# A change to a kernel

A Trainium2 kernel in raw Bass. Each change is traced through the code before it is run; then its result is given, and at the end why.

## The inputs

From the reference program:

~~~python
D_MODEL = 1024
BATCH = 1
SEQ = 256
DEPTH = 2
PLE_DIM = 256
N_EVEN = (DEPTH + 1) // 2
N_ODD = DEPTH // 2
SSD_HEADS = 16
SSD_HEAD_DIM = 64
SSD_INNER = SSD_HEADS * SSD_HEAD_DIM
SSD_GROUPS = 2
SSD_HPG = SSD_HEADS // SSD_GROUPS
SSD_STATE = 128
SSD_CONV = 4
SSD_CHUNK = 128
SSD_XBC = SSD_INNER + 2 * SSD_GROUPS * SSD_STATE
SC_DIM = 1024
SC_CONV = 3
MIX_IN = SSD_INNER + SSD_XBC + SSD_HEADS + 3 * SC_DIM
MIX_OUT = SSD_INNER + SC_DIM
ATTN_HEADS = 16
ATTN_KV_HEADS = 4
ATTN_GROUP = ATTN_HEADS // ATTN_KV_HEADS
ATTN_HEAD_DIM = 64
WINDOW = 128
ATTN_BLOCK = 128
QKV_DIM = (ATTN_HEADS + 2 * ATTN_KV_HEADS) * ATTN_HEAD_DIM
D_FF = ((8 * D_MODEL + 3 * 256 - 1) // (3 * 256)) * 256
ALPHA = (2 * DEPTH) ** 0.25
BETA = (8 * DEPTH) ** -0.25
LN_EPS = 1e-5
RMS_EPS = 1e-5
DEPTH_2 = 1
CHUNK = 64
D_MIX = D_MODEL
HEAD_DIM = 64
D_RWKV = D_MIX // 2
D_SB = D_MIX - D_RWKV
H_RWKV = D_RWKV // HEAD_DIM
H_SB = D_SB // HEAD_DIM
DECAY_LORA = 64
ICLR_LORA = 64
VRES_LORA = 32
def setup_inputs(seed=0):
    out = dict(first_inputs(seed))
    for name, value in second_inputs(seed + 1).items():
        if name != "x":
            out[name + "_2"] = value
    for name, value in third_inputs(seed + 2).items():
        if name != "x":
            out[name + "_3"] = value
    return out
def setup_inputs(seed=0):
    import zlib
    import numpy as np
    out = dict(_drawn_inputs(seed))
    spreads = {}
    factors = {'ssd_conv_b': 6.449,
     'ssd_d': 3.119,
     'ssd_norm_w': 8.0,
     'b_qkv': 5.614,
     'attn_sinks': 8.0,
     'b_o': 3.273,
     'b_ple_gate': 6.59,
     'norm1_g_2': 5.566,
     'norm2_g_2': 18.833,
     'decay_up_2': 4.528,
     'iclr_a0_2': 7.187,
     'k_k_2': 53.048,
     'k_a_2': 3.154,
     'lnx_w_2': 64.0,
     'lnx_b_2': 64.0,
     'q_norm_g_2': 33.081,
     'k_norm_g_2': 45.304,
     'sb_out_g_2': 54.048,
     'router_b_2': 53.896,
     'exp_b1_2': 41.088,
     'exp_b2_2': 64.0,
     'b_ada_3': 4.96,
     'g_pre_3': 3.423,
     'g_post_3': 37.76,
     'g_q_lat_3': 24.439,
     'g_kv_lat_3': 16.622,
     'b_merge_3': 64.0}
    for name, (base, spread) in spreads.items():
        noise = np.random.default_rng([zlib.crc32(name.encode()), seed]).standard_normal(out[name].shape)
        drawn = base * np.exp(spread * noise) if base else spread * noise
        out[name] = jnp.asarray(drawn.astype(out[name].dtype))
    for name, factor in factors.items():
        out[name] = (out[name] * factor).astype(out[name].dtype)
    return out
~~~

## The kernel

This version passes the check below. Parts that the changes do not touch are left out, as marked.

~~~python
import numpy as np
from contextlib import ExitStack
import concourse.bass as bass
from concourse import mybir
F32 = mybir.dt.float32
I32 = mybir.dt.int32
BF16 = mybir.dt.bfloat16
U32 = mybir.dt.uint32
ALU = mybir.AluOpType
ACT = mybir.ActivationFunctionType
AX = mybir.AxisListType.X
P = 128
TOK = 256
NB = TOK // P
D = 1024
DT = D // P
DEPTH = 2
PANEL = 256
# ... lines 19 to 29 left out
HD = 64
# ... lines 31 to 36 left out
RMS_EPS = 1e-6
# ... lines 38 to 55 left out
    at, out = 0, {}
# ... lines 57 to 75 left out
        half = width // 2
# ... lines 77 to 93 left out
    return np.concatenate([np.asarray(m[n], np.float32).reshape(P, w) for n, w in MATRICES], axis=1)
# ... lines 95 to 109 left out
class Signal:
    def __init__(self, sem):
        self.sem, self.base, self.raised = sem, 0, 0
    def at(self, n):
        return self.base + n
# ... lines 115 to 119 left out
    def close(self, n):
        self.base += n
class Core:
    def __init__(self, nc, a, ctx):
# ... lines 124 to 130 left out
        self.ps = ctx.enter_context(nc.psum_tensor("ps", [P, 8, 512], F32))
        self.panel_loaded = [self.counter(f"panel_loaded{s}") for s in range(RING)]
        self.panel_used = self.counter("panel_used")
        self.first_done = self.counter("first_tile_done")
        self.act_evac = self.counter("act_evac")
        self.dve_evac = self.counter("dve_evac")
        self.const_loaded = self.counter("const_loaded")
        self.chain = {e: self.counter(f"{e}_chain") for e in ("pe", "act", "dve", "pool")}
        self.sem_a, self.sem_b, self.sem_c, self.sem_d, self.sem_e = (
            self.counter(n) for n in ("stage_in", "stage_mid", "stage_exp", "stage_mul", "stage_out"))
        self.sem_f, self.sem_g, self.sem_h = self.counter("stage_aux"), self.counter("stage_aux2"), self.counter("stage_end")
        self.shared = [self.counter(f"layer_signal{i}") for i in range(64)]
        self.junk = self.sb("junk", [P, 1])
        self.rstd, self.gain = self.sb("norm_rstd", [P, TOK]), self.sb("norm_gain", [P, DT])
# ... lines 145 to 150 left out
    def sb(self, name, shape, dt=F32):
        return self.ctx.enter_context(self.nc.sbuf_tensor(name, shape, dt))
# ... lines 153 to 155 left out
        at, n = self.v_at[name]
        return self.vec[0:parts, at + i:at + i + 1]
    def vs(self, name):
        at, n = self.v_at[name]
        return self.vec[:, at:at + n]
    def m(self, name, i=0, w=None):
        at, n = self.m_at[name]
        w = w or min(n, P)
        return self.mat[:, at + i * w:at + i * w + w]
# ... lines 165 to 168 left out
    def link(self, which, eng):
        sig = self.chain[which]
        def link(ins):
            sig.base += 1
            ins.then_inc(sig.sem, 1)
            eng.wait_ge(sig.sem, sig.base)
        return link
def next_panel(core, pe):
    i = core.turn
    slot = core.slot_of(i)
# ... lines 179 to 181 left out
def issue_panels(core, sp, upto):
    while core.issued < min(upto, len(core.stream)):
        i = core.issued
        name, j, k0, kn = core.stream[i]
        slot = core.slot_of(i)
# ... lines 187 to 189 left out
        sp.dma_start(core.ring[:, slot, 0:kn * PANEL], w).then_inc(core.panel_loaded[slot].sem, 16)
        core.issued += 1
class NormTail:
    def __init__(self, core, out, src, gain, shift):
        self.core, self.out, self.src, self.gain, self.shift_of = core, out, src, gain, shift
        self.scaled, self.ready = core.sem_g, core.sem_h
    def sums(self, pe):
# ... lines 197 to 199 left out
    def root(self, dve):
        pass
    def scale(self, dve):
# ... lines 203 to 205 left out
    def shift(self, act):
# ... lines 207 to 209 left out
    def wait(self, pe, k):
        pe.wait_ge(self.ready.sem, self.ready.at(k + 1))
    def close(self):
        self.scaled.close(DT)
        self.ready.close(DT)
# ... lines 215 to 223 left out
class Woven:
    def __init__(self, programs):
        self.waiting = [[program, 0] for program in programs]
        self.slot = 0
# ... lines 228 to 232 left out
    def rest(self):
        while any(entry[1] is not None for entry in self.waiting):
            self.advance()
class Weave:
    def __init__(self, pe=(), act=(), dve=(), pool=()):
# ... lines 238 to 244 stand in the diff
    sources, hooks = {p[0]: p[1] for p in parts}, {p[0]: p[2] for p in parts if len(p) > 2}
    mine = []
    i = core.used
    while i < len(core.stream) and (core.stream[i][0] in sources or core.stream[i][0].startswith("ada")):
        mine.append(i)
        i += 1
    assert mine, name
    own = [i for i in mine if core.stream[i][0] in sources]
    kt = {n: max([core.stream[i][2] + core.stream[i][3] for i in own if core.stream[i][0] == n]) for n in sources}
    pairs = list(dict.fromkeys(core.stream[i][0:2] for i in own))
# ... lines 255 to 267 left out
    bank_of, reused, user = {}, {}, {}
# ... lines 269 to 276 left out
    core.wait_tile = wait_tile
    def wait_product(eng, i):
        n = unit_of[last_panel[i // 2]]
        if i % 2 == 0:
            eng.wait_ge(core.first_done.sem, core.first_done.at(n + 1))
        else:
            eng.wait_ge(core.panel_used.sem, core.panel_used.at(last_panel[i // 2] + 1))
    core.wait_product = wait_product
    core.bank_of_tile = lambda i: bank_of[unit_of[last_panel[i // 2]], i % 2]
    def wait_bank(pe, n, c):
        if reused[n, c] is not None:
            n, c = reused[n, c]
            q, i = units[n]
            if fast[q]:
                pe.wait_ge(seven.combined.sem, seven.combined.at(fast_panels.index(i) + 1))
            else:
                wait_tile(pe, 2 * q + c)
    with core.block() as block:
# ... lines 295 to 300 left out
        def _(pe):
# ... lines 302 to 304 left out
            for i in own:
                panel, j, k0, kn = core.stream[i]
                turn, w = next_panel(core, pe)
                assert turn == i, (turn, i)
                last = k0 + kn == kt[panel]
# ... lines 310 to 312 left out
                if fast[q]:
                    half, f = kn // 2, fast_panels.index(i)
                    for product in seven.ORDER:
# ... lines 316 to 319 left out
                        seven.wait(pe, product, f, panel, j, k0)
# ... lines 321 to 343 left out
                for c in range(0 if fast[q] or both else 2):
# ... lines 345 to 347 left out
                    if raw is not None and t < raw.COUNT:
                        for m, k in enumerate(raw.ORDER):
                            raw.before(pe, t, m)
                            mm = pe.matmul(core.ps[:, bank_of[n, c], 0:raw.WIDTH], w[:, k * PANEL + c * P:k * PANEL + c * P + P], raw.moving(k),
                                           start=(m == 0), stop=(m == DT - 1))
                    for k in range(kn if raw is None or t >= raw.COUNT else 0):
                        if raw is not None and t == raw.COUNT:
                            raw.wait(pe, k)
                        if source is not None and i == mine[0] and c == 0:
# ... lines 357 to 364 stand in the diff
                        mm.then_inc(core.first_done.sem, 1)
                    if last:
                        woven.advance()
            woven.rest()
            assert core.turn > mine[-1]
        def evacuations(eng, which):
            link = core.link(which, eng)
            if raw is not None:
                {"act": raw.scalar, "dve": raw.vector}[which](eng)
            woven = weave.on(which, eng)
            for i, (e, take, after) in enumerate(tiles):
                q, c = i // 2, i % 2
                n = unit_of[last_panel[q]]
                if fast[q] and c == 0:
                    for panel in [panel for panel in own if pair_of[panel] == q]:
# ... lines 380 to 390 left out
                        eng.wait_ge(core.panel_used.sem, core.panel_used.at(panel + 1))
# ... lines 392 to 394 left out
                if e == which:
                    if fast[q]:
                        f = fast_panels.index(last_panel[q])
                        eng.wait_ge(seven.combined.sem, seven.combined.at(f + 1))
                        part = seven.tile(f, c)
                    else:
                        wait_product(eng, i)
                        part = core.ps[:, bank_of[n, c], 0:TOK]
                    take(eng, part).then_inc(evac[which].sem, 1)
# ... lines 404 to 438 left out
    core.used = mine[-1] + 1
# ... lines 440 to 446 left out
class SevenProducts:
# ... lines 448 to 453 left out
    def __init__(self, core, s, parts, signals):
        def sb(name, shape):
            return s.enter_context(core.nc.sbuf_tensor("seven_" + name, shape, F32))
        self.core, self.names, self.groups = core, tuple(parts), {}
        self.first_pair, self.moving_of, self.keepers = {}, {}, {}
        for name, (first, moving, keeper, groups) in parts.items():
# ... lines 460 to 463 left out
        self.stage, self.part = sb("stage", [P, 2, 2 * TOK]), sb("part", [P, 3 * P])
        self.second = sb("second", [P, P])
        self.summed, self.turned, self.copied, self.combined = signals
# ... lines 467 to 470 left out
    def wait(self, pe, product, f, name, j, k0):
        if product in self.SUMMED:
            pe.wait_ge(self.summed.sem, self.summed.at(4 * f + self.SUMMED[product]))
        if product in self.TURNED and j == self.first_pair[name]:
            pe.wait_ge(self.turned.sem, self.turned.at(4 * self.groups[name, k0] + self.TURNED[product]))
# ... lines 476 to 479 left out
        at = tile[0] * PANEL + tile[1] * P
# ... lines 481 to 486 left out
    def sums(self, pool, f, i, fast_panels):
        core, summed = self.core, self.summed
        slot, kn = core.slot_of(i), core.stream[i][3]
# ... lines 490 to 517 left out
    def combine_first(self, dve, link, n, one):
        part = self.part
# ... lines 520 to 526 left out
    def keep(self, dve, link, n, panel):
        name, j, k0, _ = panel
        dve.wait_ge(self.combined.sem, self.combined.at(n + 1))
        link(self.keepers[name](dve, j, k0, self.stage[:, n % 2, :].rearrange("p (t n) -> p t n", n=TOK)))
    def close(self, panels):
        self.summed.close(4 * panels)
        self.turned.close(4 * len(self.groups))
        self.copied.close(panels)
        self.combined.close(panels)
# ... lines 536 to 539 left out
        slot = 0
# ... lines 541 to 544 left out
def bcast(ap, shape):
    return ap.to_broadcast(shape)
def copy_tiles(core, dst, eng="act", func=None, bias=None, scale=1.0):
    def take(m):
        if eng == "dve":
            return lambda e, ps: e.tensor_copy(dst(m), ps)
        if bias is None:
            return lambda e, ps: e.activation(dst(m), ps, func or ACT.Copy, scale=scale)
        return lambda e, ps: e.activation(dst(m), ps, func or ACT.Identity, bias=bias(m), scale=scale)
    return take
class Loaded:
    def __init__(self, sig):
        self.sig = sig
    def wait(self, pe, k):
        if k == 0:
            pe.wait_ge(self.sig.sem, self.sig.at(16))
    def sums(self, pe):
# ... lines 562 to 564 left out
    def shift(self, act):
        pass
    def root(self, dve):
        pass
    def scale(self, dve):
        pass
    def close(self):
        pass
class RmsNorm(NormTail):
    def __init__(self, core, out, g, scale, shift):
        gs = core.gain
        super().__init__(core, out, core.x, lambda k: gs[:, k:k + 1], lambda k: shift[:, k:k + 1])
        self.g, self.one_less = g, scale
        self.squared, self.var, self.rooted, self.summed, self.inverse = core.sem_a, core.sem_b, core.sem_c, core.sem_d, core.sem_e
    def sums(self, pe):
        core = self.core
# ... lines 581 to 585 left out
        core = self.core
# ... lines 587 to 592 left out
        core = self.core
# ... lines 594 to 599 left out
    def close(self):
        super().close()
        self.squared.close(DT)
        for sig in (self.var, self.rooted, self.summed, self.inverse):
            sig.close(1)
def ssd_layer(core, run, s):
    nc, ps = core.nc, core.ps
    ident = core.m("ident")
    def sb(name, shape):
        return s.enter_context(nc.sbuf_tensor(name, shape, F32))
# ... lines 610 to 615 left out
    parts, part_of = (s.enter_context(nc.sbuf_tensor(name, [3 * 32, w], BF16)) for name, w in (("acs_parts", TOK), ("acs_select", 32)))
# ... lines 617 to 619 left out
    xd, sq, rstd = xbc, z, seg
# ... lines 621 to 627 left out
    def conv(link, dve, dst, src, w, n, bias=None):
# ... lines 629 to 636 left out
    tiles = []
    for t in range(XBC_T):
        def take(e, p_, t=t):
            if t >= 2:
                e.wait_ge(conv_done.sem, conv_done.at(t - 1))
            return e.activation(xbp[:, t % 2, 4:4 + TOK], p_, ACT.Copy)
# ... lines 643 to 648 left out
        def take(e, p_, t=t):
            e.wait_ge(core.act_evac.sem, core.act_evac.at(C0 + t + 1))
            return e.tensor_tensor(scp[:, t, 4:4 + TOK], scp[:, t, 4:4 + TOK], p_, ALU.mult)
        def after(e, link, wait_tile, t=t):
# ... lines 653 to 656 left out
        def take(e, p_, t=t):
            return e.tensor_tensor(y_sc[:, t, :], y_sc[:, t, :], p_, ALU.mult)
# ... lines 659 to 681 left out
        link = core.link("act", act)
# ... lines 683 to 703 left out
        link(dve.scalar_tensor_tensor(out=dt[:, :], in0=dt[:, :], scalar=0.0, in1=ab[:, :], op0=ALU.max, op1=ALU.add))
        link(dve.tensor_scalar(ab[:, :], dt[:, :], acc[:, 0:1], -1.0, ALU.mult, ALU.mult))
        for c in range(NB):
            link(dve.tensor_tensor_scan(acs[:, c * P:c * P + P], core.m("ones")[0:16, :],
                                        ab[:, c * P:c * P + P], 0.0, ALU.mult, ALU.add))
# ... lines 709 to 740 left out
        for n, src in enumerate([dt[:, 0:P], dt[:, P:2 * P], acs[:, 0:P], acs[:, P:2 * P], dte[:, :]]):
# ... lines 742 to 786 left out
        for part in range(3):
# ... lines 788 to 822 left out
        link = core.link("dve", dve)
# ... lines 824 to 913 left out
    def close():
        for sig, n in ((acs_split, 1), (x_loaded, 16), (dtw_loaded, 16), (vec_loaded, 16), (mat_loaded, 16), (core.sem_e, 1)):
            sig.close(n)
        for sig, n in zip(core.shared, (1, 1, 1, XBC_T, 3, 1, 1, NB, NB, 1, 1, 1, 1, 1, *(SSD_HEADS,) * 5, DT, DT, DT, 1, 1, 1, DT, 1, 1)):
            sig.close(n)
# ... lines 919 to 923 left out
        self.core, self.run, self.n, self.first, self.alpha, self.fill = core, run, n, first, alpha, fill
# ... lines 925 to 927 left out
        self.sem = dict(zip(names, (*core.shared[28:40], *core.shared[61:63])))
# ... lines 929 to 932 left out
    def wait(self, eng, name, i):
        sig = self.sem[name]
        before = self.added_before if name == "x_added_up" else self.n * self.each[name]
        eng.wait_ge(sig.sem, sig.at(before + i))
    def inc(self, name):
        return self.sem[name].sem, 1
# ... lines 939 to 941 left out
        def take(e, p):
            x = self.core.x[:, m, :]
            if m < 6 and self.alpha != 1.0 and not self.split:
                return e.scalar_tensor_tensor(out=x, in0=x, scalar=self.alpha, in1=p, op0=ALU.mult, op1=ALU.add)
            return e.tensor_tensor(x, x, p, ALU.add)
# ... lines 947 to 953 left out
        core, ps, x, sq, ones = self.core, self.core.ps, self.core.x, self.run.sq, self.core.m("ones")
# ... lines 955 to 987 left out
        core, x, sq = self.core, self.core.x, self.run.sq
# ... lines 989 to 1003 left out
        core, x, run = self.core, self.core.x, self.run
# ... lines 1005 to 1011 left out
        core, ps, x, run, rstd = self.core, self.core.ps, self.core.x, self.run, self.core.rstd
        link = core.link("dve", dve)
        def across(t, n):
            return bcast(t[:, :].unsqueeze(1), [P, n, TOK])
        summed = 4 if self.split else 5
# ... lines 1017 to 1031 left out
        link(dve.scalar_tensor_tensor(out=late, in0=late, scalar=self.alpha, in1=across(run.shift, 2), op0=ALU.mult, op1=ALU.add))
# ... lines 1033 to 1043 left out
        link(dve.scalar_tensor_tensor(out=run.shift[:, :], in0=run.offset[:, :], scalar=-1.0, in1=run.offset[:, :], op0=ALU.mult,
                                      op1=ALU.mult))
# ... lines 1046 to 1050 left out
            dve.tensor_tensor(part, part, across(run.offset, 4), ALU.add).then_inc(*self.inc("moved"))
# ... lines 1052 to 1062 left out
    def __init__(self, core, run, first):
        self.core, self.run, self.first = core, run, first
        self.squared, self.var, self.rooted, self.summed, self.inverse = core.sem_a, core.sem_b, core.sem_c, core.sem_d, core.sem_e
    def tensor(self, pe):
        core = self.core
# ... lines 1068 to 1082 left out
        core = self.core
# ... lines 1084 to 1090 left out
    def close(self):
        self.squared.close(DT)
        for sig in (self.var, self.rooted, self.summed, self.inverse):
            sig.close(1)
ADA_BANK = 3
class Modulations:
    def __init__(self, core, run):
        self.core, self.run = core, run
        self.rows_ready, self.folded = core.shared[40:42]
        self.last = {name: max(i for i, p in enumerate(core.stream) if p[0] == name) for name in ("ada2", "ada3")}
    def step(self, pe):
        core = self.core
# ... lines 1103 to 1117 left out
        core, ps, rows = self.core, self.core.ps, self.run.rows
        half = out.shape[-1] // 2
# ... lines 1120 to 1138 left out
    def __init__(self, core, signals, prob, pt, st, mask):
        self.core, self.prob, self.pt, self.st, self.mask = core, prob, pt, st, mask
        names = ("scored", "largest", "shifted", "exped", "summed_up", "inverted", "normed", "turned", "copied", "weighed", "stored")
        self.sem = dict(zip(names, signals))
    def wait(self, eng, name, n):
        eng.wait_ge(self.sem[name].sem, self.sem[name].at(n))
    def inc(self, name):
        return self.sem[name].sem, 1
    def close(self, pairs):
        for name, sig in self.sem.items():
            sig.close(2 * pairs if name in ("scored", "largest") else pairs)
    def scores(self, pe, p):
        ps, S, W = self.core.ps, self.SCORE_AT, self.W
# ... lines 1152 to 1164 left out
        ps, ident = self.core.ps, self.core.m("ident")
# ... lines 1166 to 1174 left out
        ps, pt, T, W = self.core.ps, self.pt, self.TURN_AT, self.W
# ... lines 1176 to 1214 left out
    def store(self, dve, p):
        self.wait(dve, "weighed", p + 1)
        out = self.core.ps[:, self.TURN_AT:self.TURN_AT + 2, self.W:self.W + P]
        self.keep(dve, p, out).then_inc(*self.inc("stored"))
# ... lines 1219 to 1235 left out
    def __init__(self, core, run):
        super().__init__(core, core.shared[42:53], run.prob, run.att_pt, run.st, "band")
        self.run = run
        self.v_turned, self.v_copied = core.shared[53:55]
# ... lines 1240 to 1322 left out
    def __init__(self, core, s, bias):
        self.core, self.bias = core, bias
        self.rest = s.enter_context(core.nc.sbuf_tensor("bias_rest", [BIAS_PARTS * N_EXPERTS, N_BIAS], F32))
        self.loaded, self.cast, self.left = core.shared[58:61]
# ... lines 1327 to 1350 left out
    def close(self):
        for sig, n in ((self.loaded, 16 * BIAS_PARTS), (self.cast, 2), (self.left, 2)):
            sig.close(n)
# ... lines 1354 to 1358 left out
        def sb(name, shape):
            return s.enter_context(core.nc.sbuf_tensor(name, shape, F32))
# ... lines 1361 to 1407 left out
        def take(e, ps, m=m):
            core.wait_tile(e, first + m)
            return e.tensor_tensor(gate[:, m, :], gate[:, m, :], ps, ALU.mult)
# ... lines 1411 to 1435 left out
            def take(e, p):
                e.wait_ge(run.residual_ready.sem, run.residual_ready.at(m + 1))
                return add(e, p)
# ... lines 1439 to 1597 left out
    def wait(eng, name, n):
        eng.wait_ge(sem[name].sem, sem[name].at(n))
    def inc(name):
        return sem[name].up()
# ... lines 1602 to 2105 left out
    def wait(eng, name, n):
        eng.wait_ge(sem[name].sem, sem[name].at(n))
    def inc(name):
        return sem[name].sem, 1
    def diagonal(t):
        return t.rearrange("p (i n) -> p i n", n=P)[:, 0:3:2]
# ... lines 2112 to 2296 left out
    def __init__(self, core, y):
        self.core, self.y = core, y
        self.views = []
# ... lines 2300 to 2327 left out
class UnscaledStart:
    ORDER, BANKS, COUNT, WIDTH = (0, 1, 4, 5, 2, 3, 6, 7), (0, 1, 2, 6), 4, TOK + 1
    SUM_BANK = 7
    def __init__(self, core, s, out, first_tiles):
        def sb(name, shape):
            return s.enter_context(core.nc.sbuf_tensor("unscaled_" + name, shape, F32))
# ... lines 2334 to 2337 left out
    def at(self, eng, name, n):
        eng.wait_ge(self.sem[name].sem, self.sem[name].at(n))
    def inc(self, name):
        return self.sem[name].sem, 1
# ... lines 2342 to 2353 left out
    def wait(self, pe, k):
        self.at(pe, "h_ready", k + 1)
    def gpsimd(self, pool):
        pool.tensor_copy(self.xg[:, :, TOK], self.core.mod3[:, 0:8]).then_inc(*self.inc("columns"))
# ... lines 2358 to 2390 left out
    def take(self, t):
        def take(act, ps):
            self.at(act, "scaled", t + 1)
            return act.activation(self.first_tiles[t], self.first_tiles[t], ACT.Identity, bias=self.added[:, t:t + 1])
        return ("act", take, None)
# ... lines 2396 to 2401 left out
    def __init__(self, sig, eng, u, per_turn):
        self.sig, self.eng, self.u, self.per_turn, self.n = sig, eng, u, per_turn, 0
# ... lines 2404 to 2409 left out
def mixture_of_experts(core, h, halves_of_y, modulation, bias, ring, rw):
# ... lines 2411 to 2414 left out
    X = UNITS - E
    F = E + TOP_K
    ident = core.m("ident")
    with ExitStack() as s:
        def sb(name, shape, dt=F32):
            return s.enter_context(nc.sbuf_tensor("moe_" + name, shape, dt))
# ... lines 2421 to 2550 left out
        def sb2(name, shape, dt=F32):
            return s.enter_context(nc.sbuf_tensor("route_" + name, shape, dt))
# ... lines 2553 to 2588 left out
        with core.block() as block:
# ... lines 2590 to 2709 left out
            def _(dve):
# ... lines 2711 to 2834 left out
                last = last_pair(dve)
# ... lines 2836 to 2846 left out
            def _(sp):
# ... lines 2848 to 2880 left out
                last = last_pair(sp)
# ... lines 2882 to 2887 left out
class ExpertRing:
    def __init__(self, core, s):
        self.core = core
        self.fixed = RING // 2
        self.more = s.enter_context(core.nc.sbuf_tensor("expert_ring", [P, PAIRS - self.fixed + TWICE, 2 * SLOT], F32))
        self.loaded = [core.counter(f"expert_pair{q}") for q in range(PAIRS + TWICE)]
        self.used = core.counter("expert_panel_used")
# ... lines 2895 to 2903 left out
    def panel(self, j, odd=0):
# ... lines 2905 to 2940 left out
class Block3:
    def __init__(self, core, s):
        def sb(name, shape, dt=F32):
            return s.enter_context(core.nc.sbuf_tensor("third_" + name, shape, dt))
# ... lines 2945 to 2948 left out
        self.lat = sb("lat", [P, 4, TOK])
        self.lat_rs = sb("lat_rs", [P, 2 * TOK])
        self.z = sb("z", [P, 8, TOK])
        self.mb = sb("moba_qkv", [P, 12, TOK])
        self.q, self.kv = sb("mla_q", [P, DT, TOK]), sb("mla_kv", [P, DT + 4, TOK])
        self.merge = sb("merge", [P, 2 * DT, TOK])
        self.half_bias, self.gg = sb("half_bias", [P, 2 * DT]), sb("gg", [P, DT])
        self.part = sb("part", [P, 2, TOK])
        self.vt = sb("vt", [P, 2, NB, 4 * P])
        self.prob, self.pt = sb("prob", [P, 2, 2, 3 * P]), sb("pt", [P, 2, 3 * P])
# ... lines 2959 to 2965 stand in the diff
    ps, ident = core.ps, core.m("ident")
    lat, z, mb, q, kv, merge, part, vt = b3.lat, b3.z, b3.mb, b3.q, b3.kv, b3.merge, b3.part, b3.vt
    names = ("squared", "lat_summed", "lat_var", "lat_root", "lat_inverse", "lat_scaled", "angles_done", "sines_done", "swapped", "taken",
             "roped", "keyed", "v_turned", "v_copied", "biases_ready")
    sem = dict(zip(names, core.shared))
    b3.sem = sem
    def wait(eng, name, n):
        eng.wait_ge(sem[name].sem, sem[name].at(n))
    def inc(name):
        return sem[name].sem, 1
    tiles = [lat[:, 3, :]] + [q[:, t, :] for t in range(DT)] + [mb[:, 4 * (i % 2) + i // 2, :] for i in range(MB_ROPES)]
    source = [4] + [b3.Q0 + t + (t // 4) * 2 + 1 for t in range(DT)] + [
# ... lines 2978 to 2985 left out
    def rotations(pe):
        for i, t in enumerate(tiles):
            yield rope_slot[i]
            if i == MLA_ROPES:
                wait(pe, "v_copied", 2)
            if i == MLA_ROPES + 4:
                wait(pe, "v_copied", 4)
            if i >= 2:
                wait(pe, "taken", i if i >= MLA_ROPES else i - 1)
            pe.wait_ge(core.act_evac.sem, core.act_evac.at(source[i]))
            pe.matmul(ps[:, bank(i), 0:TOK], core.m(turned(i)), t, start=True, stop=True).then_inc(*inc("swapped"))
    def tensor(pe):
        yield 4
        wait(pe, "squared", 1)
# ... lines 3000 to 3006 left out
    def values(pe):
        for n in range(4):
            kind, b = divmod(n, NB)
            yield (34, 35, 44, 45)[n]
            if kind == 0:
                pe.wait_ge(core.act_evac.sem, core.act_evac.at(b3.V0 + 4))
                wait(pe, "taken", MLA_ROPES)
            else:
                pe.wait_ge(core.act_evac.sem, core.act_evac.at(b3.MV0 + 4))
                wait(pe, "taken", MLA_ROPES + 4)
            if n >= 1:
                wait(pe, "v_copied", n)
            src = kv[:, DT:, :] if kind == 0 else mb[:, 8:12, :]
# ... lines 3020 to 3022 left out
    def scalar(act):
        yield 3
        act.wait_ge(core.act_evac.sem, core.act_evac.at(3))
        act.activation(b3.lat_sq, lat[:, 0:3, :], ACT.Square).then_inc(*inc("squared"))
# ... lines 3027 to 3038 left out
    def vector(dve):
# ... lines 3040 to 3050 left out
        rs = b3.lat_rs
# ... lines 3052 to 3072 left out
    def gpsimd(pool):
        wait(pool, "roped", 1)
        for t in range(DT):
            pool.wait_ge(core.act_evac.sem, core.act_evac.at(b3.K0[t] + 1))
            pool.tensor_copy(kv[64:96, t, :], lat[64:96, 3, :]).then_inc(*inc("keyed"))
        yield
    def close():
        for name, n in zip(names, (1, 1, 1, 1, 1, 3, 1, 1, MLA_ROPES + MB_ROPES, MLA_ROPES + MB_ROPES, MLA_ROPES + MB_ROPES, DT, 4, 4, 1)):
            sem[name].close(n)
# ... lines 3082 to 3094 left out
def paired_attention(core, b3):
    ps, ident = core.ps, core.m("ident")
# ... lines 3097 to 3105 left out
    def wait(eng, name, n):
        eng.wait_ge(sem[name].sem, sem[name].at(n))
    def inc(name):
        return sem[name].sem, 1
# ... lines 3110 to 3158 left out
    def vector(dve):
        def shift(p):
# ... lines 3161 to 3174 left out
            dve.tensor_scalar(t[:, 1, :], t[:, 0, :], -1.0, None, ALU.mult).then_inc(*inc("shifted"))
        def normalise(p):
            pr, t = prob[:, p % 2], st[:, p % 2]
            wait(dve, "exped", p + 1)
            dve.reciprocal(t[:, 3, :], t[:, 2, :]).then_inc(*inc("inverted"))
# ... lines 3180 to 3184 left out
        def store(p):
            wait(dve, "summed", p + 1)
            o, z = (t[:, p, :].rearrange("p (b n) -> p b n", n=P) for t in (b3.o, b3.z))
            dve.tensor_tensor(o, ps[:, TURN_AT:TURN_AT + 2, W:W + P], z, ALU.mult).then_inc(*inc("stored"))
# ... lines 3189 to 3193 left out
    def scalar(act):
        def exponentials(p):
            pr, t = prob[:, p % 2], st[:, p % 2]
            wait(act, "shifted", p + 1)
            for b, (lo, hi) in enumerate(spans):
                for e in range(2):
                    x = act.activation(pr[:, e, lo:hi], pr[:, e, lo:hi], ACT.Exp, bias=t[:, 1, 2 * b + e:2 * b + e + 1],
                                       accum_out=t[:, 2, 2 * b + e:2 * b + e + 1])
# ... lines 3202 to 3209 left out
        def copy(p):
            wait(act, "turned", p + 1)
            if p >= 1:
                wait(act, "summed", p)
            act.activation(pt[:, :, :], ps[:, TURN_AT:TURN_AT + 2, 0:W], ACT.Copy).then_inc(*inc("copied"))
        steps = sorted([(SCORE[p], 1, p, exponentials) for p in range(PAIRS)] + [(SCORE[p] + 1, 0, p, normalise) for p in range(PAIRS)] + [
            (TURN[p], 2, p, copy) for p in range(PAIRS)], key=lambda x: x[:2])
        yield SCORE[0] - 3
        core.load_table(act, ACT.Exp)
        for slot, _, p, step in steps:
            yield slot
            step(p)
# ... lines 3222 to 3267 stand in the diff
        def silu(ms):
            return [("act", copy_tiles(core, lambda m: z[:, m, :], func=ACT.Silu)(m), None) for m in ms]
        def merge_gate(m):
            return ("act", lambda e, p: e.activation(merge[:, m, :], p, ACT.Tanh, bias=b3.half_bias[:, m:m + 1], scale=0.5), None)
        def mla_out(m):
            return ("dve", lambda e, p: e.scalar_tensor_tensor(out=y[:, m, :], in0=merge[:, m, :], scalar=1.0, in1=p, op0=ALU.add,
                                                               op1=ALU.mult), None)
        def moba_out(m):
            gated = merge[:, DT + m, :]
            def take(e, p):
                return e.scalar_tensor_tensor(out=gated, in0=gated, scalar=1.0, in1=p, op0=ALU.add, op1=ALU.mult)
            def after(e, link, wait_tile):
# ... lines 3280 to 3303 stand in the diff
            pe.wait_ge(b3.stored.sem, b3.stored.at(4))
            yield OB0 - 1
            pe.wait_ge(b3.stored.sem, b3.stored.at(8))
        def positions(act):
            act.dma_start(b3.pos_int[:, :], core.a["positions"]).then_inc(core.const_loaded.sem, 16)
        def merge_biases(act):
            yield 43
            wait(act, "biases_ready", 1)
        def joined(pe, k):
# ... lines 3313 to 3326 stand in the diff
        with ExitStack() as s:
            bias = s.enter_context(nc.sbuf_tensor("bias_parts", [BIAS_PARTS * N_EXPERTS, N_BIAS], BF16))
            first_block(core, bias)
            second_block(core, bias)
        third_block(core)
def tokens_last(x):
    return np.ascontiguousarray(x.reshape(x.shape[0], -1, P).transpose(2, 1, 0))
def column(v):
    return v.reshape(-1, P).T
def panels(w, width=PANEL):
# ... lines 3337 to 3352 left out
def layout(i):
# ... lines 3354 to 3405 left out
    q_lat, kv_lat, k_rope, z_mla, q_mb, k_mb, v_mb, z_mb, merge = np.split(
# ... lines 3407 to 3413 left out
    a["w_ukv"] = panels(np.concatenate([k_nope[:, 0:512], ukv[:, :, 1].reshape(128, 512), k_nope[:, 512:]], axis=1))
    a["w_om"] = panels(f["w_o_mla_3"][0])
    a["w_ob"] = panels(f["w_o_moba_3"][0])
    a["w_out3"] = panels(f["w_out_3"][0])
    a["positions"] = np.ascontiguousarray(np.broadcast_to(f["positions_3"].astype(np.int32).reshape(1, TOK), (P, TOK)))
    return a
def kernel(**inputs):
    import concourse.bacc as bacc
    from concourse.bass_utils import run_bass_kernel_spmd
    nc = bacc.Bacc("TRN2", target_bir_lowering=False, num_devices=1, dynamic_dma_scratch_size=1024)
# ... lines 3424 to 3431 stand in the diff
~~~

## The check

Each version is built for the chip and then run in the instruction-level simulator with its race detector on. The run must end, and the outputs must be finite and agree with the reference within bounds. A version can fail by a data race, a semaphore race, a deadlock, NaN or inf, wrong values, a read of memory that it has not written, or a refusal by the build. The simulator fills memory that was never written with NaN and refuses most reads of bytes that still belong to an earlier tile. The race detector takes semaphore waits and drains, with what follows from them, as order. Queue order serves between TensorE's matmuls and transposes, except in the row-tile case below; on another engine it does not order a compute instruction's write after an earlier compute instruction's read, whatever the distance. It also counts as data races, when nothing orders them, two engines on one PSUM bank and 32-partition quadrant, reads included; two matmuls from different row tiles of one tiling mode into one bank and quadrant; and two Pool instructions in which different Q7 cores both read or both write the same 16 partitions, the cores being counted from each operand's start partition. A wait on an engine's compute instruction covers its earlier compute instructions. Most reads of SBUF or PSUM bytes last written under another tensor's name are refused, padding included.

## Change 1, to the kernel above

~~~diff
--- before.py
+++ after.py
@@ -238,7 +238,7 @@
         self.programs = {"pe": pe, "act": act, "dve": dve, "pool": pool}
     def on(self, which, eng):
         return Woven([program(eng) for program in self.programs[which]])
-def linear(core, name, src, tiles, head=None, act_work=None, pool_work=None, source=None, sync_work=None, weave=None, banks=4, seven=None, raw=None, by_rows=()):
+def linear(core, name, src, tiles, head=None, act_work=None, pool_work=None, source=None, sync_work=None, weave=None, banks=4, seven=None, raw=None, by_rows=(), by_tokens=()):
     nc = core.nc
     weave = weave or Weave()
     parts = [(name, src)] if src is not None else name
@@ -357,8 +357,11 @@
                             source.wait(pe, k)
                         if hook is not None and c == 0:
                             hook(pe, k0 + k)
-                        mm = pe.matmul(core.ps[:, bank_of[n, c], 0:TOK], w[:, k * PANEL + c * P:k * PANEL + c * P + P],
-                                       sources[panel](k0 + k), start=(k0 + k == 0), stop=(k0 + k == kt[panel] - 1))
+                        if panel in by_tokens:
+                            held, moved = sources[panel](k0 + k)[:, c * P:c * P + P], w[:, k * PANEL:k * PANEL + PANEL]
+                        else:
+                            held, moved = w[:, k * PANEL + c * P:k * PANEL + c * P + P], sources[panel](k0 + k)
+                        mm = pe.matmul(core.ps[:, bank_of[n, c], 0:TOK], held, moved, start=(k0 + k == 0), stop=(k0 + k == kt[panel] - 1))
                     if c == 1:
                         mm.then_inc(core.panel_used.sem, 1)
                     elif last:
@@ -2959,7 +2962,10 @@
         self.st = sb("st", [P, 2, 4, 4])
         self.o = sb("o", [P, 8, TOK])
         self.lat_sq = self.merge[:, 0:3, :]
-        self.y, self.out, self.out_sq = self.h, self.mb[:, 0:DT, :], self.q
+        self.y = self.h
+        self.x_rows, self.out_rows = sb("x_rows", [P, NB, D]), sb("out_rows", [P, NB, D])
+        self.gg_row = sb("gg_row", [P, D])
+        self.row_sums, self.row_var = sb("row_sums", [P, NB, 4]), sb("row_var", [P, NB, 2])
 ROPE_BANK, SCORE_AT, TURN_AT = 3, 4, 6
 MLA_ROPES, MB_ROPES = 9, 8
 def projections(core, b3):
@@ -3222,46 +3228,129 @@
     def close():
         for name in names:
             sem[name].close(2 * PAIRS if name == "scored" else PAIRS)
-    b3.stored = sem["stored"]
+    b3.stored, b3.shifted = sem["stored"], sem["shifted"]
     return tensor, scalar, vector, close
-def last_norm(core, b3, first):
-    ps, x = core.ps, core.x
-    out, sq, rs = b3.out, b3.out_sq, core.rstd
-    squared, var, root, summed, inverse, added = core.sem_a, core.sem_b, core.sem_c, core.sem_d, core.sem_e, core.sem_f
-    def tensor(pe):
-        for m in range(DT):
-            yield min(first + m + 1, first + DT - 1)
-            pe.wait_ge(squared.sem, squared.at(m + 1))
-            mm = pe.matmul(ps[:, 4, 0:TOK], core.m("ones"), sq[:, m, :], start=(m == 0), stop=(m == DT - 1))
-        mm.then_inc(summed.sem, 1)
-    def scalar(act):
-        yield first - 1
+class LastNorm:
+    X_SLOTS, GG_SLOT, X_BANKS = (61, 63, 65, 67), 70, (3, 4, 5, 3)
+    def __init__(self, core, b3, first):
+        self.core, self.b3, self.first = core, b3, first
+        names = ("squared", "var", "root", "gg_on_diagonal", "gg_spread", "added", "x_turned", "x_copied")
+        self.sem = dict(zip(names, (core.sem_a, core.sem_b, core.sem_c, core.sem_d, core.sem_e, core.sem_f, core.sem_g, core.sem_h)))
+        self.sem["gg_copied"] = core.shared[39]
+    def wait(self, eng, name, n):
+        eng.wait_ge(self.sem[name].sem, self.sem[name].at(n))
+    def inc(self, name):
+        return self.sem[name].sem, 1
+    def diagonal(self):
+        return self.b3.out_rows[:, 0, :].rearrange("p (k n) -> p k n", n=P)
+    def tensor(self, pe):
+        core, b3 = self.core, self.b3
+        for g, slot in enumerate(self.X_SLOTS):
+            yield slot
+            if g == 0:
+                b3.wait(pe, "taken", MLA_ROPES + MB_ROPES)
+                b3.wait(pe, "v_copied", 4)
+                pe.wait_ge(b3.shifted.sem, b3.shifted.at(8))
+            if g == 3:
+                self.wait(pe, "x_copied", 1)
+            for i in range(4):
+                c, k = divmod(4 * g + i, DT)
+                mm = pe.transpose(core.ps[:, self.X_BANKS[g], i * P:i * P + P], core.x[:, k, c * P:c * P + P], core.m("ident"))
+            mm.then_inc(*self.inc("x_turned"))
+        yield self.GG_SLOT
+        self.wait(pe, "gg_on_diagonal", 1)
+        self.wait(pe, "x_copied", 3)
+        for k in range(DT):
+            mm = pe.matmul(core.ps[:, 4 + k // 4, k % 4 * P:k % 4 * P + P], core.m("ones"), self.diagonal()[:, k, :], start=True, stop=True)
+        mm.then_inc(*self.inc("gg_spread"))
+    def gpsimd(self, pool):
+        yield 30
+        b3 = self.b3
+        b3.wait(pool, "biases_ready", 1)
+        b3.wait(pool, "keyed", DT)
+        pool.tensor_tensor(self.diagonal(), bcast(self.core.m("ident").unsqueeze(1), [P, DT, P]),
+                           bcast(b3.gg[:, :].unsqueeze(2), [P, DT, P]), ALU.mult).then_inc(*self.inc("gg_on_diagonal"))
+    def scalar(self, act):
+        core, b3 = self.core, self.b3
+        flat = b3.x_rows[:, :, :].rearrange("p c n -> p (c n)")
+        for g, slot in enumerate(self.X_SLOTS):
+            yield slot
+            self.wait(act, "x_turned", g + 1)
+            act.activation(flat[:, 512 * g:512 * g + 512], core.ps[:, self.X_BANKS[g], :], ACT.Copy).then_inc(*self.inc("x_copied"))
+        yield self.GG_SLOT
+        self.wait(act, "gg_spread", 1)
+        for i in range(2):
+            act.activation(b3.gg_row[:, 512 * i:512 * i + 512], core.ps[:, 4 + i, :], ACT.Copy).then_inc(*self.inc("gg_copied"))
         core.load_table(act, ACT.Sqrt)
-        yield first + DT - 1
-        act.wait_ge(var.sem, var.at(1))
-        act.activation(rs[:, :], rs[:, :], ACT.Sqrt).then_inc(root.sem, 1)
-        for half in range(2):
-            act.wait_ge(added.sem, added.at(half + 1))
-            act.dma_start(core.a["out"][:, 4 * half:4 * half + 4, :], x[:, 4 * half:4 * half + 4, :]).then_inc(core.const_loaded.sem, 16)
-        act.wait_ge(core.const_loaded.sem, core.const_loaded.at(48))
-    def vector(dve):
-        yield first + DT - 1
-        dve.wait_ge(summed.sem, summed.at(1))
-        dve.tensor_scalar(rs[:, :], ps[:, 4, 0:TOK], 1.0 / D, RMS_EPS, ALU.mult, ALU.add).then_inc(var.sem, 1)
-        dve.wait_ge(root.sem, root.at(1))
-        dve.reciprocal(rs[:, :], rs[:, :]).then_inc(inverse.sem, 1)
-        dve.wait_ge(inverse.sem, inverse.at(1))
-        link = core.link("dve", dve)
-        for half in range(2):
-            part = slice(4 * half, 4 * half + 4)
-            link(dve.tensor_tensor(out[:, part, :], out[:, part, :], bcast(rs[:, :].unsqueeze(1), [P, 4, TOK]), ALU.mult))
-            dve.tensor_tensor(x[:, part, :], x[:, part, :], out[:, part, :], ALU.add).then_inc(added.sem, 1)
-    return tensor, scalar, vector
+        for t in range(DT):
+            yield self.first + t
+            q, c = divmod(t, NB)
+            core.wait_product(act, self.first + t)
+            act.activation(b3.q[:, t, :], core.ps[:, core.bank_of_tile(self.first + t), 0:PANEL], ACT.Square, scale=0.5,
+                           accum_out=b3.row_sums[:, c, q:q + 1]).then_inc(*self.inc("squared"))
+            if q == 3:
+                self.wait(act, "var", c + 1)
+                act.activation(b3.row_var[:, c, 1:2], b3.row_var[:, c, 1:2], ACT.Sqrt).then_inc(*self.inc("root"))
+    def take(self, t):
+        b3 = self.b3
+        q, c = divmod(t, NB)
+        part = slice(q * PANEL, q * PANEL + PANEL)
+        def take(dve, ps):
+            if t == 0:
+                self.wait(dve, "gg_copied", 2)
+            if t < 5:
+                self.wait(dve, "squared", t + 1)
+            return dve.tensor_tensor(b3.out_rows[:, c, part], ps, b3.gg_row[:, part], ALU.mult)
+        return ("dve", take, None)
+    def vector(self, dve):
+        b3 = self.b3
+        link = self.core.link("dve", dve)
+        sums, var, x, out = b3.row_sums, b3.row_var, b3.x_rows, b3.out_rows
+        def before_last(c):
+            self.wait(dve, "squared", 5 + c)
+            link(dve.tensor_reduce(var[:, c, 0:1], sums[:, c, 0:3], AX, ALU.add))
+            link(dve.tensor_scalar(var[:, c, 0:1], var[:, c, 0:1], 1.0 / D, RMS_EPS, ALU.mult, ALU.add))
+        def variance(c):
+            self.wait(dve, "squared", 7 + c)
+            dve.scalar_tensor_tensor(out=var[:, c, 1:2], in0=sums[:, c, 3:4], scalar=1.0 / D, in1=var[:, c, 0:1], op0=ALU.mult,
+                                     op1=ALU.add).then_inc(*self.inc("var"))
+        def inverse(c):
+            self.wait(dve, "root", c + 1)
+            link(dve.reciprocal(var[:, c, 1:2], var[:, c, 1:2]))
+        def add(c, half):
+            part = slice(512 * half, 512 * half + 512)
+            dve.scalar_tensor_tensor(out=x[:, c, part], in0=out[:, c, part], scalar=var[:, c, 1:2], in1=x[:, c, part], op0=ALU.mult,
+                                     op1=ALU.add).then_inc(*self.inc("added"))
+        for c in range(NB):
+            yield self.first + 4 + c
+            before_last(c)
+        yield self.first + 6
+        self.wait(dve, "x_copied", 4)
+        variance(0)
+        inverse(0)
+        add(0, 0)
+        yield self.first + 7
+        variance(1)
+        add(0, 1)
+        inverse(1)
+        add(1, 0)
+        add(1, 1)
+    def store(self, sp):
+        core, x = self.core, self.b3.x_rows
+        for n in range(2 * NB):
+            c, half = divmod(n, 2)
+            self.wait(sp, "added", n + 1)
+            sp.dma_start(core.a["out"][:, c, 512 * half:512 * half + 512], x[:, c, 512 * half:512 * half + 512]).then_inc(core.const_loaded.sem, 16)
+        sp.wait_ge(core.const_loaded.sem, core.const_loaded.at(80))
+    def close(self):
+        for name, n in (("squared", DT), ("var", 2), ("root", 2), ("gg_on_diagonal", 1), ("gg_spread", 1), ("added", 4), ("x_turned", 4),
+                        ("x_copied", 4), ("gg_copied", 2)):
+            self.sem[name].close(n)
 def third_block(core):
     nc, x = core.nc, core.x
     with ExitStack() as s:
         b3 = Block3(core, s)
-        lat, z, mb, q, kv, merge, o, y, out, h = b3.lat, b3.z, b3.mb, b3.q, b3.kv, b3.merge, b3.o, b3.y, b3.out, b3.h
+        lat, z, mb, q, kv, merge, o, y, h = b3.lat, b3.z, b3.mb, b3.q, b3.kv, b3.merge, b3.o, b3.y, b3.h
         start = UnscaledStart(core, s, h, [lat[:, m, :] for m in range(4)])
         def plain(dst, ms):
             return [("act", copy_tiles(core, lambda m: dst[:, m, :])(m), None) for m in ms]
@@ -3280,24 +3369,19 @@
                 wait_tile(e, OB0 + m)
                 e.tensor_tensor(y[:, m, :], y[:, m, :], gated, ALU.add).then_inc(y_ready.sem, 1)
             return ("dve", take, after)
-        def scaled_out(m):
-            def take(e, p):
-                e.activation(b3.out_sq[:, m, :], p, ACT.Square, scale=0.5).then_inc(core.sem_a.sem, 1)
-                return e.activation(out[:, m, :], p, ACT.Copy, scale=b3.gg[:, m:m + 1])
-            return ("act", take, None)
         tiles = ([start.take(t) for t in range(start.COUNT)] + plain(mb, range(4)) + silu(range(4)) + plain(q, range(4)) + silu((4, 5)) + plain(q, range(4, 8))
                  + silu((6, 7)) + plain(kv, range(4)) + plain(mb, (4, 5)) + plain(kv, range(8, 12)) + plain(mb, (6, 7))
                  + plain(kv, range(4, 8)) + plain(mb, range(8, 12)) + [merge_gate(m) for m in range(16)])
         OM0 = len(tiles)
         OB0, OUT0 = OM0 + DT, OM0 + 2 * DT
-        tiles += [mla_out(m) for m in range(DT)] + [moba_out(m) for m in range(DT)] + [scaled_out(m) for m in range(DT)]
+        last = LastNorm(core, b3, OUT0)
+        tiles += [mla_out(m) for m in range(DT)] + [moba_out(m) for m in range(DT)] + [last.take(t) for t in range(DT)]
         b3.Q0, b3.MQ0, b3.MK0, b3.V0, b3.MV0, b3.K0 = 12, 4, 28, 30, 40, (24, 25, 26, 27, 36, 37, 38, 39)
         pe_work, act_work, dve_work, pool_work, close = projections(core, b3)
         def wait(eng, name, n):
             eng.wait_ge(b3.sem[name].sem, b3.sem[name].at(n))
         b3.wait = wait
         pe_att, act_att, dve_att, close_att = paired_attention(core, b3)
-        pe_last, act_last, dve_last = last_norm(core, b3, OUT0)
         y_ready = core.shared[25]
         def outputs(pe):
             yield OM0 - 1
@@ -3313,14 +3397,14 @@
             pe.wait_ge(y_ready.sem, y_ready.at(k + 1))
         sources = [("w_in3", lambda k: h[:, k, :]), ("w_uq", lambda k: lat[:, k, :]), ("w_ukv", lambda k: lat[:, 2, :]),
                    ("w_om", lambda k: o[:, k, :]), ("w_ob", lambda k: o[:, 4 + k, :]), ("w_out3", lambda k: y[:, k, :], joined)]
-        linear(core, sources, None, tiles, act_work=positions, banks=3, raw=start,
-               weave=Weave((*pe_work, pe_att, outputs, pe_last), (start.shift, act_work, act_att, merge_biases, act_last),
-                           (dve_work, dve_att, dve_last), (pool_work,)))
+        linear(core, sources, None, tiles, act_work=positions, sync_work=last.store, banks=3, raw=start, by_tokens=("w_out3",),
+               weave=Weave((*pe_work, pe_att, outputs, last.tensor), (start.shift, act_work, act_att, merge_biases, last.scalar),
+                           (dve_work, dve_att, last.vector), (pool_work, last.gpsimd)))
+        last.close()
         close()
         close_att()
-        for sig, n in ((core.sem_a, DT), (core.sem_b, 1), (core.sem_c, 1), (core.sem_d, 1), (core.sem_e, 1), (core.sem_f, 2), (y_ready, DT)):
-            sig.close(n)
-        core.const_loaded.close(48)
+        y_ready.close(DT)
+        core.const_loaded.close(80)
 def blocks_kernel(nc, a):
     with ExitStack() as ctx:
         core = Core(nc, a, ctx)
@@ -3424,8 +3508,8 @@
     arrays = layout(inputs)
     a = {n: nc.dram_tensor(f"{n}_dram", v.shape, mybir.dt.from_np(v.dtype), kind="ExternalInput").ap()
          for n, v in arrays.items()}
-    a["out"] = nc.dram_tensor("out_dram", (P, DT, TOK), F32, kind="ExternalOutput").ap()
+    a["out"] = nc.dram_tensor("out_dram", (P, NB, D), F32, kind="ExternalOutput").ap()
     blocks_kernel(nc, a)
     r = run_bass_kernel_spmd(nc, [{f"{n}_dram": v for n, v in arrays.items()}], core_ids=[0])
     out = r.results[0]["out_dram"]
-    return np.ascontiguousarray(out.transpose(2, 1, 0)).reshape(1, TOK, D)
+    return np.ascontiguousarray(out.transpose(1, 0, 2)).reshape(1, TOK, D)
~~~

### Trace

1. The diff, hunk by hunk.
- `linear` gains `by_tokens`. For `w_out3` the stationary operand becomes `y[:, k, c*P:c*P+P]`, the moving one `w[:, k*PANEL:k*PANEL+PANEL]`; bank and start/stop are unchanged.
- `Block3` drops `out`, `out_sq` and adds `x_rows`, `out_rows` [P,2,1024], `gg_row` [P,1024], `row_sums` [P,2,4], `row_var` [P,2,2].
- `last_norm` becomes `LastNorm`: transposes of `core.x` into banks 3,4,5,3, a spread of `gg` into banks 4,5, squares on ScalarE, takes on VectorE, four stores from SP. Semaphores `sem_a` to `sem_h`, `shared[39]`.
- `scaled_out` goes; the last eight tiles are `last.take(t)` on "dve".
- The weave gains four programs; `const_loaded.close(80)`.
- `out_dram` is (P, NB, D), transposed (1,0,2) on the host.

2. Tile numbers. 4+4+4+4+2+4+2+4+2+4+2+4+4+16 = 60, so OM0 = 60, OB0 = 68, OUT0 = `first` = 76. These agree with MQ0 = 4, Q0 = 12, K0 from 24, V0 = 30, MV0 = 40. With `banks=3` the linear tiles after the first four (`raw.COUNT`) appear to use banks 0 to 2; the lines that fill `bank_of` are left out.

3. Matmul by tokens. Panel q of `w_out3`, half c: output partitions are tokens c*128 onward, columns are features q*256 onward, 256 wide, equal to TOK. `divmod(t, NB)` gives t=0 → (0,0), t=3 → (1,1), t=7 → (3,1), matching tile i = 2q+c. The hook `joined` still waits at c == 0 for `y_ready` of each k, which covers both token halves of `y[:, k, :]`. Shapes and order hold.

4. Transposes. g=0: 4g+i = 0..3, c=0, k=0..3, bank 3, `flat[0:512]`. g=1: k=4..7, bank 4, `flat[512:1024]`. g=2: c=1, bank 5. g=3: bank 3 again after `x_copied` 1, the copy of g=0. Bank 3 was the rotation and value bank; `taken` 17 and `v_copied` 4 end that use. Banks 4,5 held scores; `shifted.at(8)` is waited at g=0, and `stored.at(8)` at slot 67 shows PAIRS = 8. Lines 3161 to 3174, where the scores are read, are left out; the last line of `shift` raises `shifted`. Could `shifted` 8 at slot 61 deadlock? SCORE is left out, so this stays open.

5. The spread. `gg_on_diagonal` 1 and `x_copied` 3 (banks 4 and 5 drained by g=1, g=2) precede eight matmuls: k=0 bank 4 columns 0:128, k=5 bank 5 columns 128:256, k=7 bank 5 columns 384:512. Each has start=True; the Trainium skill, PSUM, states that such a flag clears written-bits, not data, and nothing accumulates here. Ones times a diagonal puts `gg[n,k]` at column k*128+n on every partition, the feature order of `column`. The Pool instruction starts all operands at partition 0 and waits `keyed` 8 for its own earlier copies. The writer of `gg` is left out; `biases_ready` is the wait used.

6. Reuse of `out_rows[:,0,:]`. Pool writes, TensorE reads up to `gg_spread`, ScalarE waits it and raises `gg_copied` 2, and take 0 waits `gg_copied` 2 before its write. Later takes follow that wait on the VectorE queue. The chain closes it.

7. Two engines on one output bank. Each tile t is now read by ScalarE (`act.activation(b3.q[:, t, :], core.ps[:, core.bank_of_tile(...)...], ACT.Square`) and by VectorE (`dve.tensor_tensor(b3.out_rows[:, c, part], ps, ...)`), all 128 partitions. The Trainium skill, PSUM, states that two readers on one bank and quadrant collide. For t<5 the take waits `squared` t+1. For t=5,6,7 the take has no such wait, so the order must come from `vector`:
- `before_last(0)` at slot 80 waits `squared` 5, `before_last(1)` at slot 81 waits `squared` 6 (tile t=5),
- `variance(0)` at slot 82 waits `squared` 7 (t=6),
- `variance(1)` at slot 83 waits `squared` 8 (t=7).
So work at slot `first+t` waits for square t. It covers take t only if slot s runs before the take of tile s.

8. Which comes first, slot s or take s? `Woven.advance` and its call in `evacuations` are left out; printed programs fix the convention. On TensorE `woven.advance()` follows the tile's matmuls. On ScalarE, `scalar` in `projections` has `yield 3` then `act.wait_ge(core.act_evac.sem, core.act_evac.at(3))` for tiles 0..2; this passes under either placement, unless slot 3 ran before take 2. The removed `scalar` had `yield first + DT - 1` then waited `var`, which needs `summed`, which needs `squared` 8, raised inside the ScalarE take of tile first+7. Had slot first+7 run before that take on the same queue, the passing kernel would have deadlocked. So slot first+7 runs after the take of tile first+7 (tile 83, the last). `merge_biases` with `yield 43` guarding merge tile 44 agrees: slot s runs after take s and before take s+1. A placement of slot 43 before take 43 would also be safe, but the deadlock argument excludes it unless slot 83 is left to `rest()`. TensorE shows the count: `yield OM0 - 1` guards tile OM0 and advance follows a tile, so slot s follows tile s there; `Woven` is the same class on all engines.

9. VectorE queue under that convention: take 4 (waits `squared` 5), slot 80 (waits 5), take 5 with only `wait_product` and `squared` 5 known, slot 81 (waits 6), take 6, slot 82 (waits 7), take 7, slot 83 (waits 8). Take 5 reads its bank once `panel_used` arrives; ScalarE's square of t=5 waits on the same `wait_product` and starts at the same moment. Does anything put one before the other? ScalarE waits on VectorE only at `var` c+1, after square 6. VectorE has seen `squared` 5, which covers squares 0..4 only. Both read one bank unordered. Takes 6 and 7 are one short in the same way: 6 known where 7 is needed, 7 where 8 is needed.

10. Cross-check with `add(0, 1)`. It reads `out[:,0,512:1024]`, written by takes 4 and 6, and sits at slot 83 with no wait on `dve_evac`; `add(1,1)` reads take 7's output. These need take 7 ahead of slot 83's end. After take 7 comes `variance(1)`, then `link(reciprocal)` in `inverse(1)`, whose wait covers earlier VectorE instructions, so `add(1,1)` is ordered. `add(0,1)` is covered by the link in `inverse(0)` at slot 82 only if take 6 precedes slot 82, which is the convention of step 8. If slot s ran before take s, `add(0,1)` would follow take 6 without a wait. So either placement leaves an unordered pair, and the layout of `vector` fits step 8.

11. Remaining places. Stores wait `added` n+1; 16 + 4×16 = 80 matches. Closes match the increments: squared 8, var 2, root 2, added 4, x 4, gg_copied 2. `sums[:,c,0:3]` is written by t = c, 2+c, 4+c, covered by `squared` 5+c. SBUF grows by 8192+8192+4096+32+16 bytes a partition; the total cannot be formed. The host transpose gives token c*128+p.

12. Weighing. The unordered ScalarE and VectorE reads of the bank of tile 81 (t=5) follow from printed lines and the slot convention, and hold on every schedule for the detector. A refusal for space would come earlier but is not shown; a deadlock at `shifted` 8 is only possible. The forecast is a data race, a PSUM bank conflict at take 5.

Verdict before the run: it fails with a data race (chance of passing: 27 in 100).

### Result

The version failed with a data race.

~~~text
PsumBankConflict: PSUM bank conflict (core 0): Activation READ(ps) and the earlier DVE READ(ps) both use PSUM bank 0, partitions 0-31, and nothing orders them: the earlier instruction is DVE instruction #1961 and engine Activation is only synchronized with DVE instructions through #1956.
Prior Instruction I-13694 : DVE TensorTensor wait:S[panel_used]>=218 out=[dt.float32@third_out_rows_set+1536:[[2048, 128], [1, 256]]] in=[dt.float32@ps_set:[[4096, 128], [1, 256]], dt.float32@third_gg_row_set+512:[[1024, 128], [1, 256]]] op=AluOpType.mult  update:S[dve_evac]++1
Current Instruction I-13278 : ACT Activation wait:S[panel_used]>=218 out=[dt.float32@third_mla_q_set+1280:[[2048, 128], [1, 256]], dt.float32@third_row_sums_set+6:[[8, 128], [1, 1]]] in=[dt.float32@ps_set:[[4096, 128], [1, 256]], 0, 0.5, 0] func=ActivationFunctionType.Square  update:S[stage_in]++1
~~~

## Trying a fix

Step 9 found this. `third_out_rows+1536` is c=1, q=2, so take 5; `row_sums+6` and `mla_q+1280` are square 5, both reading bank 0 after `panel_used`. The test `if t < 5:` leaves takes 5, 6 and 7 without their squares' waits.

~~~diff
--- before.py
+++ after.py
@@ -3299,6 +3299,5 @@
             if t == 0:
                 self.wait(dve, "gg_copied", 2)
-            if t < 5:
-                self.wait(dve, "squared", t + 1)
+            self.wait(dve, "squared", t + 1)
             return dve.tensor_tensor(b3.out_rows[:, c, part], ps, b3.gg_row[:, part], ALU.mult)
         return ("dve", take, None)
~~~

Every take now follows the square that reads its bank, so `dve_evac` also covers that read for a later bank reuse. No cycle appears: square 6 raises `squared` before ScalarE waits `var` 1, and square 7 raises it before `var` 2. Counts and space stay unchanged. The left-out `Woven` placement and a second hidden fault, such as the order before `add(0, 1)`, are the remaining risks; passing is likely. Chance of passing: 88 in 100.

The patched version passed the check.

The pass confirms that waiting for the matching square in every take removes the conflict, with no deadlock; the patched version was not run on a chip. The patch cures the fault: two engines' reads of one bank and quadrant need some order, and only an illegal overlap is given up. Under the slot placement of step 8, the `squared` waits in `before_last` and `variance` now repeat what the takes have already waited for. The parts for takes 6 and 7 were not tested alone.

## Why change 1 failed

The check, and the Trainium skill, PSUM, treat two engines on one bank and quadrant as a conflict unless ordered, reads included. Before the change `scaled_out` made both reads on ScalarE, so there was one reader. On a chip the harm comes if the reads overlap, likely as both start on one count: that page measured `PSUM_COLLISION`, status 1004, with mostly wrong data.

The trace in hindsight. The verdict was right, and step 9 decided it, resting on steps 7 and 8. Step 1 counts four programs gained by the weave, but three of them replace `pe_last`, `act_last` and `dve_last`, so the net gain is `last.gpsimd` alone. In step 10 only `add(1, 1)` needs take 7; `add(0, 1)` needs takes 4 and 6.

Step 8 inferred the slot placement while `Woven.advance` is left out. The message bears it out: had `before_last(1)` come ahead of take 5, its wait for `squared` 6 would have ordered the pair. The counts agree: if ScalarE had seen VectorE through take 2, then #1956 to #1961 fits take 2, take 3, take 4, the two instructions of `before_last(0)` and take 5. With slots ahead of takes, `before_last(1)` would add two more before take 5. Steps 2, 4 and 5 also rested on left-out lines (`bank_of`, SCORE, the writer of `gg`).

The patched version passes, so neither space nor a deadlock at `shifted` 8, both left open in the trace, is a fault. The gap at takes 6 and 7 was never reported by itself; it follows from the code. The pair that step 10 feared under the other placement did not show.

To carry over. When a change puts two engines on one PSUM bank and quadrant, even if both only read, check for every tile index that a wait, direct or through other waits, orders one access after the completion of the other. Where the wait is conditional on the index, place the substitute waits against the takes slot by slot.
